# A change to a kernel

A Trainium2 kernel in raw Bass. Each change is traced through the code before it is run; then its result is given, and at the end why.

## The inputs

From the reference program:

~~~python
D_MODEL = 1024
BATCH = 1
SEQ = 512
DEPTH = 2
N_MIXERS = 4
EPS = 1e-6
Q_BLOCK = 128
D_FF = 4 * D_MODEL
DSA_HEADS = 8
DSA_HEAD_DIM = D_MODEL // DSA_HEADS
IDX_HEADS = 8
IDX_DIM = 64
TOPK_MAX = 256
DSA_IN = 3 * D_MODEL + IDX_HEADS * IDX_DIM + IDX_DIM + IDX_HEADS
CONV_WIDTH = 31
MLA_HEADS = 16
MLA_Q_LORA = 384
MLA_KV_LORA = 256
MLA_NOPE = 64
MLA_ROPE = 32
MLA_V = 64
ROPE_THETA = 10000.0
MLA_IN = MLA_Q_LORA + MLA_KV_LORA + MLA_ROPE
GDN_HEADS = 8
GDN_DK = 128
GDN_DV = 128
GDN_CONV = 4
GDN_CHUNK = 64
GDN_HK = GDN_HEADS * GDN_DK
GDN_HV = GDN_HEADS * GDN_DV
GDN_IN = 2 * GDN_HK + 2 * GDN_HV + 2 * GDN_HEADS
_first_inputs = first_inputs
_narrow_inputs = first_inputs
N_EVEN = (DEPTH + 1) // 2
N_ODD = DEPTH // 2
NORM_EPS = 1e-6
RG_WIDTH = D_MODEL
RG_HEADS = 8
RG_HEAD_DIM = RG_WIDTH // RG_HEADS
RG_CONV = 4
RG_C = 8.0
RG_CONV_LEFT = 2
SC_WIDTH = D_MODEL
SC_CONV = 3
SC_CONV_LEFT = 1
EVEN_IN = 2 * RG_WIDTH + 4 * SC_WIDTH
EVEN_MIX = RG_WIDTH + SC_WIDTH
def setup_inputs(seed=0):
    out = dict(first_inputs(seed))
    for name, value in second_inputs(seed + 1).items():
        if name != "x":
            out[name + "_2"] = value
    return out
def setup_inputs(seed=0):
    import zlib
    import numpy as np
    out = dict(_drawn_inputs(seed))
    spreads = {}
    factors = {'even_norm_post_2': 2.693,
     'rg_conv_b_2': 8.0,
     'rg_gate_b_2': 8.0,
     'odd_norm_post_2': 3.616,
     'gla_norm_g_2': 3.165}
    for name, (base, spread) in spreads.items():
        noise = np.random.default_rng([zlib.crc32(name.encode()), seed]).standard_normal(out[name].shape)
        drawn = base * np.exp(spread * noise) if base else spread * noise
        out[name] = __import__('jax').numpy.asarray(drawn.astype(out[name].dtype))
    for name, factor in factors.items():
        out[name] = (out[name] * factor).astype(out[name].dtype)
    return out
~~~

## The kernel

This version passes the check below. Parts that the changes do not touch are left out, as marked.

~~~python
from contextlib import ExitStack
import numpy as np
import concourse.bass as bass
from concourse import mybir
F32 = mybir.dt.float32
F32R = mybir.dt.float32r
ALU = mybir.AluOpType
ACT = mybir.ActivationFunctionType
P = 128
S = 512
T = S // P
D = 1024
KD = D // P
FF = 4 * D
# ... lines 15 to 56 left out
LOW, HIGH = [0, 1, 2, 3], [4, 5, 6, 7]
class Signal:
    def __init__(self, sem, keys, step=1):
        self.sem, self.step, self.raised = sem, step, 0
        self.keys = [k if isinstance(k, tuple) else (k,) for k in keys]
        self.value = {k: step * (i + 1) for i, k in enumerate(self.keys)}
    def at(self, *key):
        return self.sem, self.value[key]
    def last(self):
        return self.sem, self.step * len(self.keys)
    def up(self, *key):
        assert self.keys[self.raised] == key, (self.keys[self.raised], key)
        self.raised += 1
        return self.sem, self.step
# ... lines 71 to 79 left out
        self.engine, self.seen = engine, {}
    def wait_ge(self, sem, value):
        if self.seen.get(id(sem), 0) < value:
            self.seen[id(sem)] = value
            self.engine.wait_ge(sem, value)
# ... lines 85 to 87 left out
def weight_units(a):
    units = []
    def add(name, src, cols, k0, k1, per=None):
# ... lines 91 to 102 left out
    add("idx", dsa_in, [(3 * D + HEADS * IDX_DIM, IDX_DIM + HEADS)], 0, KD, KD)
    for name, c in (("qi", 3 * D), ("v0", 2 * D), ("v1", 2 * D + 512), ("q0", 0), ("k0", D), ("q1", 512),
                    ("k1", D + 512)):
# ... lines 106 to 109 left out
    for g in range(KD):
        add(f"pw1{g}", a["conv_w_pw1"][0], [(g * P, P), (D + g * P, P)], 0, KD)
# ... lines 112 to 115 left out
    for name, c in (("xa0", 0), ("gc0", 4 * D), ("xb0", 2 * D), ("gb0", 3 * D), ("zb0", 5 * D),
                    ("xa1", 512), ("gc1", 4 * D + 512), ("xb1", 2 * D + 512), ("gb1", 3 * D + 512),
                    ("zb1", 5 * D + 512), ("za0", D), ("za1", D + 512)):
        add(name, even_in, [(c, 512)], 0, KD)
    for name, n, k in (("eout_b0", 0, KD), ("eout_a0", 0, 0), ("eout_a1", 1, 0), ("eout_b1", 1, KD)):
# ... lines 121 to 123 left out
    add("lr", odd_in, [(3 * D, 2 * GLA_RANK)], 0, KD, KD)
    for name, c in (("gk", 512), ("gr0", 2 * D), ("gv0", D), ("gv1", D + 512), ("gr1", 2 * D + 512)):
# ... lines 126 to 129 left out
def product_banks():
    banks = {"idx": LOW, "qi": HIGH, "v0": LOW, "v1": HIGH, "q0": LOW, "k0": HIGH, "q1": LOW, "k1": LOW,
             "dsa_out0": LOW, "dsa_out1": HIGH, "pw20": HIGH, "pw21": LOW}
    for layer, (one, two) in enumerate(((LOW, HIGH), (HIGH, LOW))):
# ... lines 134 to 140 left out
    for i, name in enumerate(("xa0", "gc0", "xb0", "gb0", "zb0", "xa1", "gc1", "xb1", "gb1", "zb1", "za0", "za1",
                              "eout0", "eout1", "gq", "lr", "gk")):
        banks[name] = LOW if i % 2 else HIGH
    for name in ("gr0", "gv0", "gv1", "gr1", "oout0"):
        banks[name] = LOW
    banks["oout1"] = HIGH
# ... lines 147 to 165 left out
def build(nc, a, out):
    ctx = ExitStack()
    with ctx:
# ... lines 169 to 173 left out
        BANKS = product_banks()
        def sb(name, shape, dt=F32, scope=ctx):
            return scope.enter_context(nc.sbuf_tensor(name, shape, dt))
        H = sb("residual", [P, T, D])
# ... lines 178 to 184 left out
        gain_row = sb("gain_row", [P, D])
# ... lines 186 to 192 left out
        bank = [ctx.enter_context(nc.psum_tensor(f"bank{i}", [P, 512], F32)) for i in range(8)]
        with ExitStack() as scope:
            vT = sb("v_tok", [P, T, D], scope=scope)
# ... lines 196 to 221 left out
        with ExitStack() as scope:
# ... lines 223 to 226 left out
            with ExitStack() as taps_scope:
                diag = sb("conv_diag", [P, sum(len(v) for v in PE_TAPS.values()), P], scope=taps_scope)
                gate = [sb(f"conv_gate{i}", [P, S], scope=taps_scope) for i in range(2)]
                part = [sb(f"conv_product{i}", [P, S], scope=taps_scope) for i in range(3)]
            CH = sb("conv_hi", [P, KD, S], F32R, scope=scope)
            CL = sb("conv_lo", [P, KD, S], F32R, scope=scope)
        with ExitStack() as scope:
# ... lines 234 to 237 left out
            R = sb("rg_r", [P, 4, S], scope=scope)
            I = sb("rg_i", [P, 4, S], scope=scope)
# ... lines 240 to 250 left out
        with ExitStack() as scope:
            gq = sb("gla_q", [P, GLA_HEADS, S], scope=scope)
            gk = sb("gla_k", [P, GLA_HEADS, S], scope=scope)
            gv = sb("gla_v", [P, T, D], scope=scope)
            gr = sb("gla_r", [P, T, D], scope=scope)
# ... lines 256 to 277 left out
        POST = [[R, I], [gq, gk]]
        GAINS = [lambda k: V("mix_g0", k), lambda k: V("mlp_g0", k), lambda k: V("mix_g1", k),
                 lambda k: V("mlp_g1", k), lambda k: final_even[:, k:k + 1], lambda k: V("odd_g", k)]
        def stat(n, c, t=None):
            return norm_stat[:, n, c, :] if t is None else norm_stat[:, n, c, t:t + 1]
        def half_of(t, n):
            return H[:, t, n * 512:(n + 1) * 512]
# ... lines 285 to 287 left out
        def by_rows(u, ap):
            return ap.rearrange("p (k n) -> p k n", k=units[u].per)
        TAP_SUM = [bank[2], bank[3]]
        TAP_BANK = {6: 6, 7: 7}
        MEAN_BANK, VAR_BANK, ROOT_BANK = 0, 1, 2
        SILU_BANKS = [3, 0, 1]
        def conv_part(part_no):
            return (slice(0, S // 2), slice(S // 2, S), slice(0, S))[part_no]
        flat_spare = spare[:, :, :].rearrange("p t n -> p (t n)")
        def chunks(ap):
            return ap.rearrange("p (c n) -> p c n", n=CHUNK)
        def signal(name, keys, step=1):
            return Signal(ctx.enter_context(nc.semaphore(name)), keys, step)
        def pairs(m, n):
            return [(i, j) for i in range(m) for j in range(n)]
        con_in = signal("con_landed", ["turning"], 16)
        con2_in = signal("con2_landed", ["rest"], 16)
        vec_in = signal("vec_landed", ["all"], 16)
        x_in = [signal(f"x_landed{q}", ["x"], 16) for q in range(4)]
        row_in = signal("gain_row_landed", ["b_pw2", "final_g", "even_post", "odd_post"], 16)
        raw_in = [signal(f"raw_landed{i}", [(u, p) for u in every_unit[i::RAW] for p in range(len(units[u].parts))], 16)
                  for i in range(RAW)]
# ... lines 310 to 316 stand in the diff
        def done(name):
            return used.at(UNITS[name][-1])
        gains = signal("gains_made", ["final_even"])
        eps_set = signal("eps_set", ["eps"])
        turned = signal("x_turned", pairs(6, KD))
        x_hi = signal("x_hi_rounded", pairs(6, KD))
        x_lo = signal("x_lo_split", pairs(6, KD))
        updated = signal("residual_updated", [(n, h, t) for n in (1, 2, 3, 4) for h in range(2) for t in range(T)])
        down_added = signal("down_added", [(l, n, t) for l in range(2) for n in range(2) for t in range(T)])
        squared = signal("residual_squared", [(n, h, t) for n in range(6) for h in range(2) for t in range(T)])
        stat_sum = signal("squares_summed", range(6))
        stat_root = signal("root_taken", range(6))
        rstd = signal("rstd_made", range(6))
        row_diag = signal("row_diagonals", [0, 1, 2, 4])
        row_mm = signal("row_product", [0, 1, 2, 4])
        row = signal("row_copied", range(5))
        index_act = signal("index_key_act", ["narrow", "root", "hi"])
        index_dve = signal("index_key_dve", ["scaled", "variance", "normalised", "gained", "lo"])
        index_pe = signal("index_key_turned", ["narrow", "ki"])
        qi_hi = signal("qi_hi_rounded", range(HEADS))
        qi_lo = signal("qi_lo_split", range(HEADS))
        scored = signal("scores_made", SCORES)
# ... lines 339 to 405 left out
        gb_out = signal("gb_multiplied", GJ)
        gb_row = signal("gb_scaled", GJ)
        zb_in = signal("zb_scaled", GJ)
        zb_silu = signal("zb_silu", GJ)
        yb_mul = signal("yb_multiplied", GJ)
        yb_hi = signal("yb_hi_rounded", GJ)
        yb_lo = signal("yb_lo_split", GJ)
        za_in = signal("za_scaled", GJ)
        za_silu = signal("za_silu", GJ)
        ya_mul = signal("ya_multiplied", GJ)
        ya_hi = signal("ya_hi_rounded", GJ)
        ya_lo = signal("ya_lo_split", GJ)
        POST_KEYS = [(l, n, t) for l in range(2) for n in range(2) for t in range(T)]
        post_sq = signal("post_squared", POST_KEYS)
        post_taken = signal("post_gained", POST_KEYS)
        post_sum = signal("post_summed", pairs(2, T))
        post_root = signal("post_root", pairs(2, T))
        post_rstd = signal("post_rstd", pairs(2, T))
        even_tile = signal("even_tile_product", range(T - 1))
        odd_tile = signal("odd_tile_product", range(T - 1))
        post_scaled = signal("post_scaled", [0, 1])
# ... lines 427 to 432 stand in the diff
            if n == 0:
                return x_in[2 * half + 1].at("x")
            if n == 5:
                return post_at(0, t, half)
            return updated.at(n, half, t)
        q_gla = signal("gla_q_scaled", range(4))
        k_gla = signal("gla_k_scaled", range(4))
        wg_zero = signal("wg_zeroed", ["zero"])
        lr_out = signal("lr_scaled", ["lr"])
        z_mm = signal("z_product", HEAD_DIRS)
        z_in = signal("z_biased", HEAD_DIRS)
        z_ln = signal("z_ln", HEAD_DIRS)
        g_out = signal("g_made", HEAD_DIRS)
        r_silu = signal("gr_silu", pairs(2, T))
        gv_out = signal("gv_copied", pairs(2, T))
        g_cum = signal("g_cumulated", HEAD_DIRS)
        e1_out = signal("e1_exp", HEAD_DIRS)
        e2_out = signal("e2_exp", HEAD_DIRS)
        g_left = signal("g_left", HEAD_DIRS)
        g_exp = signal("g_left_exp", HEAD_DIRS)
        q_dec = signal("q_decayed", HEAD_DIRS)
        k_dec = signal("k_decayed", HEAD_DIRS)
        k_left = signal("k_left", HEAD_DIRS)
        intra_mm = signal("intra_product", HEAD_DIRS)
        k_turned = signal("k_turned", HEAD_DIRS)
        intra_out = signal("intra_masked", HEAD_DIRS)
        intra_sum = signal("intra_summed", range(GLA_HEADS))
        kst_out = signal("k_turned_copied", HEAD_DIRS)
        st_mm = signal("state_product", [(h, q, d) for h in range(GLA_HEADS) for q in range(2) for d in range(2)])
        st_out = signal("state_made", [(h, d, n + 1) for h in range(GLA_HEADS) for q in range(2) for d in range(2)
                                       for n in quad_steps(q)])
        o_mm = signal("head_product", HEAD_TILES)
        o_sq = signal("head_squared", HEAD_TILES)
        o_root = signal("head_root", HEAD_TILES)
        y_out = signal("head_scaled", HEAD_TILES)
        y_turned = signal("y_turned", range(KD))
        y_hi = signal("y_hi_rounded", range(KD))
        y_lo = signal("y_lo_split", range(KD))
        own_act, own_dve = Own(ctx.enter_context(nc.semaphore("act_own"))), Own(ctx.enter_context(nc.semaphore("dve_own")))
        block = ctx.enter_context(nc.Block())
# ... lines 473 to 482 stand in the diff
                e.matmul(o, sh, ml, start=False, stop=False)
                m = e.matmul(o, sl, mh, start=False, stop=last)
                if end is not None:
                    m.then_inc(*end)
            def by_features(name, x, ready, first=True, last=True):
                xh, xl = x
                k = 0
                for u in UNITS[name]:
                    per, cols = units[u].per, units[u].cols
                    wh, wl = (by_rows(u, ap) for ap in ring(u)[1:])
                    for kk in range(per):
                        yield k
                        if kk == 0:
                            w.wait_ge(*w_lo.at(u))
                        w.wait_ge(*ready(k))
                        n = (cols + P - 1) // P
                        for j, b in enumerate(BANKS[name][:n]):
                            m = min(P, cols - j * P)
                            if first and k == 0:
                                empty(b)
                            at = slice(j * P, j * P + m)
                            end = used.up(u) if kk == per - 1 and j == n - 1 else None
                            trio(bank[b][0:m, :], first and k == 0, last and k == KD - 1,
                                 (wh[:, kk, at], wl[:, kk, at]), (xh[:, k, :], xl[:, k, :]), end)
                        k += 1
            def by_tokens(name, banks, x, ready, first=True, last=True):
                xh, xl = x
                k, rows = 0, len(UNITS[name]) * units[UNITS[name][0]].per
                for u in UNITS[name]:
                    per, cols = units[u].per, units[u].cols
                    wh, wl = (by_rows(u, ap) for ap in ring(u)[1:])
                    for kk in range(per):
# ... lines 515 to 517 left out
                        for t, b in enumerate(banks):
# ... lines 519 to 521 left out
                            at = slice(t * P, (t + 1) * P)
                            end = used.up(u) if kk == per - 1 and t == T - 1 else None
                            trio(bank[b][:, 0:cols], first and k == 0, last and k == rows - 1,
                                 (xh[:, k, at], xl[:, k, at]), (wh[:, kk, :], wl[:, kk, :]), end)
                        k += 1
            def tile_by_tile(name, banks, x, ready, tile_sig, first):
                xh, xl = x
                for t, b in enumerate(banks):
# ... lines 530 to 532 left out
                    for u in UNITS[name]:
# ... lines 534 to 536 left out
                        for kk in range(per):
                            w.wait_ge(*ready(k, t))
                            at = slice(t * P, (t + 1) * P)
# ... lines 540 to 548 left out
            def turn_x(n, k, b):
                empty(b)
                w.wait_ge(*con_in.last())
                for t in range(T):
                    w.wait_ge(*tile_marks(n, k // 4, t))
                    m = e.transpose(bank[b][:, t * P:(t + 1) * P], H[:, t, k * P:(k + 1) * P], ident)
# ... lines 555 to 562 left out
            for k in range(KD):
                for t in range(T):
                    w.wait_ge(*con_in.last())
                    w.wait_ge(*x_in[k // 2].last())
                    m = e.transpose(bank[k][:, t * P:(t + 1) * P], H[:, t, k * P:(k + 1) * P], ident)
# ... lines 568 to 720 left out
            for n, k in enumerate(MEAN_ORDER):
# ... lines 722 to 768 left out
                    free[BANKS[f"xb{g}"][j]] = xb_out.at(g, j)
                for k in by_features(f"gb{g}", X, x4):
                    if 3 <= k <= 6:
                        gate_products(g, 1, WJ[2 * k - 6:2 * k - 4], other(BANKS[f"gb{g}"]))
                for j in range(4):
                    free[BANKS[f"gb{g}"][j]] = gb_out.at(g, j)
                for k in by_features(f"zb{g}", X, x4):
                    pass
                for j in range(4):
                    free[BANKS[f"zb{g}"][j]] = zb_in.at(g, j)
            for g in range(2):
                for k in by_features(f"za{g}", X, x4):
                    pass
                for j in range(4):
                    free[BANKS[f"za{g}"][j]] = za_in.at(g, j)
            YB = (YBH, YBL)
            def yb_ready(k, t):
                return yb_lo.at(k // 4, k % 4)
            def ya_ready(k, t):
                return ya_lo.at(k // 4, k % 4)
            for k in by_tokens("eout_b0", BANKS["eout0"], YB, yb_ready, True, False):
                pass
# ... lines 791 to 797 stand in the diff
                for k, b in enumerate(other(BANKS["eout1"])):
                    empty(b)
                    w.wait_ge(*post_at(0, t, 0))
                    m = e.transpose(bank[b][:, t * P:(t + 1) * P], H[:, t, k * P:(k + 1) * P], ident)
                    if t == T - 1:
# ... lines 803 to 809 stand in the diff
            def x5(k, t=0):
                return x_lo.at(5, k)
            for k in by_features("gq", X, x5):
                if k in (1, 2):
                    for kk in (2 + 2 * k, 3 + 2 * k):
                        turn_x(5, kk, LOW[kk % 4])
                elif k == 4:
                    make_row(4, LOW[0])
            for j in range(4):
                free[HIGH[j]] = q_gla.at(j)
            for k in by_features("lr", X, x5):
                pass
            free[0] = lr_out.at("lr")
            def z_product(h, d, banks):
                b = banks[(2 * h + d) % 4]
                empty(b)
                w.wait_ge(*wg_in.last())
                w.wait_ge(*lr_out.at("lr"))
                wz = stt[0:2 * GLA_RANK, d, h // 2, (h % 2) * P:(h % 2 + 1) * P]
                e.matmul(bank[b][:, :], wz, lrT, start=True, stop=True).then_inc(*z_mm.up(h, d))
                free[b] = z_in.at(h, d)
            for k in by_features("gk", X, x5):
# ... lines 832 to 840 left out
            def intra(h, d):
# ... lines 842 to 845 left out
                for t in range(T):
                    at = slice(t * P, (t + 1) * P)
# ... lines 848 to 852 left out
                for t in range(T):
                    at = slice(t * P, (t + 1) * P)
# ... lines 855 to 933 left out
            for k in by_tokens("oout0", LOW, X, lambda k, t: y_lo.at(k)):
# ... lines 935 to 955 left out
            for t in range(T):
                free[LOW[t]] = post_taken.at(1, 0, t)
            for t in tile_by_tile("oout1", HIGH, X, lambda k, t: y_lo.at(k), odd_tile, True):
                free[HIGH[t]] = post_taken.at(1, 1, t)
        @block.scalar
        def scalar_program(e):
# ... lines 962 to 981 left out
            def round_x(n, k, b, x_free):
                w.wait_ge(*turned.at(n, k))
                w.wait_ge(*gains.last())
                if x_free is not None:
                    w.wait_ge(*x_free)
                e.activation(XH[:, k, :], bank[b][:, :], ACT.Copy, scale=GAINS[n](k)).then_inc(*x_hi.up(n, k))
            def add_squares(n, half):
                for t in range(T):
                    w.wait_ge(*tile_marks(n, half, t))
                    square_into(half_of(t, half), stat(n, half, t), squared, n, half, t)
            def square_into(src, total, sig, *key):
                junk = spare[:, 0:src.shape[-1] // P, :].rearrange("p t n -> p (t n)")
                if spare_free[0] is not None:
                    w.wait_ge(*spare_free[0])
                e.activation(junk, src, ACT.Square, accum_out=total).then_inc(*sig.up(*key))
                spare_free[0] = sig.at(*key)
            def take_root(n):
                w.wait_ge(*eps_set.last())
                w.wait_ge(*stat_sum.at(n))
                e.activation(stat(n, 2), stat(n, 2), ACT.Sqrt, bias=epsc[:, 0:1],
                             scale=1.0 / D).then_inc(*stat_root.up(n))
            def copy_row(i, b, dst):
                w.wait_ge(*row_mm.at(i))
                e.activation(dst[:, :], bank[b][:, :], ACT.Copy, scale=float(D)).then_inc(*row.up(i))
# ... lines 1006 to 1027 left out
            for j, b in enumerate(HIGH):
# ... lines 1029 to 1041 left out
            def copy_v(n, banks):
                w.wait_ge(*done(f"v{n}"))
                w.wait_ge(*rstd.at(0))
                for t, b in enumerate(banks):
# ... lines 1046 to 1058 left out
            for j, b in enumerate(LOW):
# ... lines 1060 to 1087 left out
            for j, b in enumerate(LOW):
# ... lines 1089 to 1139 left out
            def make_diag():
                k, i = diag_due.pop(0)
                w.wait_ge(*con_in.last())
                e.activation(diag[:, DIAGS.index((k, i)), :], ident, ACT.Copy,
                             scale=V("dw_w", k * CONV_W + i)).then_inc(*diag_out.up(k, i))
            def tap_product():
# ... lines 1146 to 1154 left out
                e.activation(part[products[0] % 3][:, :], src, ACT.Copy, scale=weight).then_inc(*part_out.up(k, i))
# ... lines 1156 to 1185 left out
            for n, k in enumerate(MEAN_ORDER):
# ... lines 1187 to 1224 left out
            def decays(g, d):
                w.wait_ge(*coef_out.last())
# ... lines 1227 to 1246 left out
            for g in range(2):
                for k in stream(f"xa{g}"):
# ... lines 1249 to 1253 left out
                    elif g == 0 and k == 5:
                        for t in range(T):
                            w.wait_ge(*h_scaled.at(t))
                            for n in range(2):
                                square_into(half_of(t, n), stat(4, 4 + n, t), h_squared, t, n)
                    elif g == 0 and k == 6:
                        w.wait_ge(*h_sum.last())
                        e.activation(stat(4, 6), stat(4, 6), ACT.Sqrt, bias=epsc[:, 0:1],
                                     scale=1.0 / D).then_inc(*h_root.up("root"))
# ... lines 1263 to 1266 left out
                for k in stream(f"gc{g}"):
                    if g == 0 and k == 1:
                        w.wait_ge(*vec_in.last())
# ... lines 1270 to 1296 left out
                    if i >= 1:
                        w.wait_ge(*yb_mul.at(g, i - 1))
                        e.activation(YBH[:, 4 * g + i - 1, :], sc[:, i - 1, :], ACT.Copy).then_inc(*yb_hi.up(g, i - 1))
            for g in range(2):
                for k in stream(f"za{g}"):
                    pass
                split_to(UNITS[f"za{g}"][-1] + 1 + RING)
                for j in range(4):
                    if j in (1, 3):
                        split_to(UNITS[f"za{g}"][-1] + 1 + RING + (j + 1) // 2)
                    w.wait_ge(*za_in.at(g, j))
                    e.activation(silu[j % 2][:, :], silu[j % 2][:, :], ACT.Silu).then_inc(*za_silu.up(g, j))
            w.wait_ge(*done("za1"))
            for k in range(KD):
                w.wait_ge(*ya_mul.at(k // 4, k % 4))
                e.activation(XH[:, k, :], ya[:, k, :], ACT.Copy).then_inc(*ya_hi.up(k // 4, k % 4))
            e.preload_act_table_set("sqrt_and_others")
            def post_square(layer, n, t, b, mark):
                w.wait_ge(*mark)
                square_into(bank[b][:, :], stat(4 + layer, 4 + n, t), post_sq, layer, n, t)
            def post_rest(layer, t):
                w.wait_ge(*post_sum.at(layer, t))
# ... lines 1319 to 1325 stand in the diff
            for k in stream("eout_b0"):
                pass
            for k in stream("eout_a0"):
                pass
            for k in stream("eout_a1"):
                if 1 <= k <= 4:
                    post_square(0, 0, k - 1, BANKS["eout0"][k - 1], done("eout_a0"))
            split_to(UNITS["eout_b1"][0] + RING)
            for t in range(T):
                if t == T - 1:
                    split_to(UNITS["gq"][0] + 2)
                post_square(0, 1, t, BANKS["eout1"][t], done("eout_b1") if t == T - 1 else even_tile.at(t))
                post_rest(0, t)
            for k in range(4):
                round_x(5, k, other(BANKS["eout1"])[k], done("eout_a1"))
            split_to(UNITS["gq"][0] + RING)
            add_squares(5, 0)
            add_squares(5, 1)
            for k in stream("gq"):
                if k in (1, 2):
                    for kk in (2 + 2 * k, 3 + 2 * k):
                        round_x(5, kk, LOW[kk % 4], done("eout_a1"))
# ... lines 1348 to 1367 left out
            def silu_r(n, banks):
                w.wait_ge(*done(f"gr{n}"))
                for t, b in enumerate(banks):
                    e.activation(gr[:, t, n * 512:(n + 1) * 512], bank[b][:, :], ACT.Silu,
                                 scale=stat(5, 2, t)).then_inc(*r_silu.up(n, t))
            def copy_gv(n, banks):
                w.wait_ge(*done(f"gv{n}"))
                for t, b in enumerate(banks):
# ... lines 1376 to 1383 left out
            def exps(h, d):
                i, g = h % 2, G[:, d, h, :]
                w.wait_ge(*g_cum.at(h, d))
                w.wait_ge(*(o_mm.at(h - 2, T - 1) if h >= 2 else g_out.last()))
# ... lines 1388 to 1391 left out
            def copy_kst(h, d):
                w.wait_ge(*k_turned.at(h, d))
                w.wait_ge(*(o_mm.at(h - 1, T - 1) if h else z_mm.last()))
# ... lines 1395 to 1438 left out
            for k in stream("oout0"):
# ... lines 1440 to 1461 left out
            for t in range(T):
                post_square(1, 0, t, LOW[t], done("oout0"))
            for t in range(T):
                post_square(1, 1, t, HIGH[t], done("oout1") if t == T - 1 else odd_tile.at(t))
                post_rest(1, t)
        @block.vector
        def vector_program(e):
# ... lines 1469 to 1481 left out
            def diagonals(i, column):
                w.wait_ge(*con_in.last())
# ... lines 1484 to 1486 left out
            def by_row(i, dst, b, made, sig, *key):
                w.wait_ge(*made)
# ... lines 1489 to 1493 left out
            w.wait_ge(*vec_in.last())
# ... lines 1495 to 1502 left out
            for i, at in enumerate((slice(IDX_DIM, P), slice(0, IDX_DIM))):
# ... lines 1504 to 1531 left out
            for i, at in enumerate((slice(0, IDX_DIM), slice(IDX_DIM, P))):
                m = e.tensor_tensor(kiL[i][at, :], kiT[at, :], kiH[at, :].bitcast(F32), ALU.subtract)
            m.then_inc(*index_dve.up("lo"))
            for j, b in enumerate(HIGH):
# ... lines 1536 to 1540 left out
            w.wait_ge(*con2_in.last())
# ... lines 1542 to 1565 left out
            for j, b in enumerate(HIGH):
                by_row(0, kT[:, j, :], b, done("k0"), k_out, j)
            def attention_step(i):
# ... lines 1569 to 1582 left out
                if i < len(ATTENTION):
                    h, t = ATTENTION[i]
                    n, p, top, total = (t + 1) * P, prob[i % 4], att[:, i % 4, 0:1], att[:, i % 4, 1:2]
# ... lines 1586 to 1596 left out
                    w.wait_ge(*own_dve.after(e.reciprocal(total, total)))
                    e.tensor_scalar(p[:, 0:n], p[:, 0:n], total, None, ALU.mult).then_inc(*prob_out.up(h, t))
            for i in range(14):
                attention_step(i)
            for j, b in enumerate(LOW):
# ... lines 1602 to 1604 left out
            def add_tiles(banks, made, sig, *key, n, scale=None, also=None):
                w.wait_ge(*made)
                if scale is not None:
                    w.wait_ge(*squared_rstd[scale])
                for t, b in enumerate(banks):
                    if also is not None:
                        w.wait_ge(*also.at(n, t))
                    hh = half_of(t, n)
                    if scale is None:
                        m = e.tensor_tensor(hh, bank[b][:, :], hh, ALU.add)
                    else:
                        m = e.scalar_tensor_tensor(out=hh, in0=bank[b][:, :], scalar=stat(scale, 3, t), in1=hh,
# ... lines 1617 to 1661 left out
            def tap():
                side = turn[0] % 2
                if lanes[side] is None and jobs:
                    k, taps = jobs.pop(0)
                    lanes[side] = (k, list(taps))
                if lanes[side] is None:
                    side = 1 - side
                    if lanes[side] is None:
# ... lines 1670 to 1672 left out
                i, total = taps.pop(0), TAP_SUM[side][:, :]
                src, weight = cu[:, k, i:i + S], V("dw_w", k * CONV_W + i)
                w.wait_ge(*u_out.at(k))
                if lane_mark[side] is not None:
                    w.wait_ge(*lane_mark[side])
                if i == 0:
                    m = e.tensor_scalar(total, src, weight, V("dw_b", k), ALU.mult, ALU.add)
                elif k == 0 and i == 1:
                    m = e.tensor_scalar(total, src, weight, None, ALU.mult)
                else:
                    dst = total if taps or (k == 0 and i % 2) else cc[:, k, :]
                    m = e.scalar_tensor_tensor(out=dst, in0=src, scalar=weight, in1=total, op0=ALU.mult, op1=ALU.add)
# ... lines 1685 to 1729 left out
            w.wait_ge(*var_root.last())
# ... lines 1731 to 1753 left out
            def long_conv(g, short_conv):
# ... lines 1755 to 1759 left out
                for j, b in enumerate(BANKS[f"xa{g}"]):
# ... lines 1761 to 1771 left out
            def make_coef():
                w.wait_ge(*lam_abs.last())
# ... lines 1774 to 1809 left out
            for g in range(2):
                if g == 0:
# ... lines 1812 to 1816 left out
                    for t in range(T):
                        e.scalar_tensor_tensor(out=H[:, t, :], in0=H[:, t, :], scalar=stat(4, 2, t), in1=gain_row[:, :],
                                               op0=ALU.mult, op1=ALU.mult).then_inc(*h_scaled.up(t))
                    w.wait_ge(*h_squared.last())
                    e.tensor_tensor(stat(4, 6), stat(4, 4), stat(4, 5), ALU.add).then_inc(*h_sum.up("sum"))
                    w.wait_ge(*h_root.last())
# ... lines 1823 to 1831 left out
                for j, b in enumerate(BANKS[f"gc{g}"]):
# ... lines 1833 to 1840 left out
                for j, b in enumerate(BANKS[f"xb{g}"]):
# ... lines 1842 to 1858 left out
                for j, b in enumerate(BANKS[f"gb{g}"]):
# ... lines 1860 to 1876 left out
                        e.tensor_tensor(sc[:, j, :], sc[:, j, :], silu[j % 2][:, :],
                                        ALU.mult).then_inc(*yb_mul.up(g, j))
                    if i >= 2:
                        j = i - 2
                        w.wait_ge(*yb_hi.at(g, j))
                        e.tensor_tensor(YBL[:, 4 * g + j, :], sc[:, j, :], YBH[:, 4 * g + j, :].bitcast(F32),
                                        ALU.subtract).then_inc(*yb_lo.up(g, j))
            for g in range(2):
                for i in range(4 + 1):
                    if i < 4:
                        if i >= 2 or g:
                            w.wait_ge(*(ya_mul.at(g, i - 2) if i >= 2 else ya_mul.at(0, i + 2)))
                        else:
                            w.wait_ge(*yb_mul.at(1, i + 2))
                        by_row(2, silu[i % 2][:, :], BANKS[f"za{g}"][i], done(f"za{g}"), za_in, g, i)
                    if i >= 1:
                        j = i - 1
                        w.wait_ge(*za_silu.at(g, j))
                        w.wait_ge(*scanned.at(g, 1, j))
                        e.tensor_tensor(ya[:, 4 * g + j, :], ya[:, 4 * g + j, :], silu[j % 2][:, :],
                                        ALU.mult).then_inc(*ya_mul.up(g, j))
            for k in range(KD):
# ... lines 1899 to 1911 stand in the diff
                e.reciprocal(total, total).then_inc(*post_rstd.up(layer, t))
                w.wait_ge(*post_rstd.at(layer, t))
                w.wait_ge(*post_taken.at(layer, 1, t))
                for n in range(2):
                    if (t, n) != (T - 1, 1):
# ... lines 1917 to 1926 stand in the diff
            for k in range(4, KD):
                split_x(5, k, LOW[k % 4])
            take_rstd(5)
            diagonals(4, stat(5, 2))
            for j, b in enumerate(HIGH):
                by_row(4, gq[:, j, :], b, done("gq"), q_gla, j)
            e.memset(wg, 0.0).then_inc(*wg_zero.up("zero"))
            by_row(4, lrT, 0, done("lr"), lr_out, "lr")
            def z_log(h, d, b):
                z = G[:, d, h, :]
                w.wait_ge(*z_mm.at(h, d))
                e.tensor_scalar(z, bank[b][:, :], V("gla_b", d * GLA_HEADS + h), None, ALU.add).then_inc(*z_in.up(h, d))
                w.wait_ge(*z_ln.at(h, d))
                w.wait_ge(*own_dve.after(e.scalar_tensor_tensor(out=z, in0=z, scalar=0.0, in1=z_tmp[d][:, :], op0=ALU.min,
                                                                op1=ALU.subtract)))
                e.tensor_scalar(z, z, 1.0 / GLA_NORM, None, ALU.mult).then_inc(*g_out.up(h, d))
            for i, (h, d) in enumerate(HEAD_DIRS[:5]):
                z_log(h, d, LOW[i % 4])
            for j, b in enumerate(HIGH):
                by_row(4, gk[:, j, :], b, done("gk"), k_gla, j)
            for i, (h, d) in enumerate(HEAD_DIRS[5:]):
                z_log(h, d, HIGH[(i + 5) % 4])
            r_gained, decay_kept = {}, {}
            def gain_r(n):
                w.wait_ge(*head_in.last())
# ... lines 1952 to 1985 left out
            def states(h, q, d):
                i, order, pair = h % 2, chunk_order(d), (4, 5) if (q + d) % 2 == 0 else (6, 7)
                w.wait_ge(*st_mm.at(h, q, d))
                w.wait_ge(*(o_mm.at(h - 1, T - 1) if h else z_mm.last()))
# ... lines 1990 to 2029 left out
            decays(2, 1)
            for t in range(T):
                head_out(1, t)
            intra(2, 0)
            intra(2, 1)
            quads(2, 0)
            quads(2, 1)
            gain_r(1)
            for k in range(4):
                split_y(k)
            decays(3, 0)
            decays(3, 1)
            for t in range(T):
                head_out(2, t)
            split_y(4)
            split_y(5)
            intra(3, 0)
            intra(3, 1)
            quads(3, 0)
            quads(3, 1)
            for t in range(T):
                head_out(3, t)
# ... lines 2052 to 2060 stand in the diff
            w = Waits(e)
            split = [0]
            def split_to(n):
                while split[0] < min(n, len(units)):
                    u = split[0]
                    src, hi, lo = ring(u)
                    w.wait_ge(*raw_in[u % RAW].at(u, len(units[u].parts) - 1))
                    w.wait_ge(*w_hi.at(u))
                    e.tensor_tensor(lo, src, hi.bitcast(F32), ALU.subtract).then_inc(*w_lo.up(u))
                    split[0] += 1
            def ahead_of(name, rows=None):
                k = 0
                for u in UNITS[name]:
                    if rows is None or k < rows:
                        split_to(u + AHEAD)
                    k += units[u].per
            split_to(3)
            ahead_of("idx")
            ahead_of("qi")
            def mask(t):
                c = bias[:, t, t * P:(t + 1) * P]
                w.wait_ge(*score_added.at(t, HEADS - 1))
# ... lines 2083 to 2100 left out
            def add_product():
# ... lines 2102 to 2109 left out
                e.tensor_tensor(cc[:, k, :], cc[:, k, :], part[added[0] % 3][:, :],
# ... lines 2111 to 2122 left out
                due += [(g, i) for i in POOL_TAPS.get(g, [])]
            split_to(UNITS["pw20"][0] + RING)
            while due:
                add_product()
            def add_bias(n):
                w.wait_ge(*row_in.at("b_pw2"))
                for t in range(T):
                    e.tensor_tensor(half_of(t, n), half_of(t, n), gain_row[:, n * 512:(n + 1) * 512],
                                    ALU.add).then_inc(*bias_added.up(n, t))
            add_bias(0)
            add_bias(1)
            ahead_of("pw20")
            ahead_of("pw21")
            mlp(1)
            for g in range(2):
                for name in ("xa", "gc", "xb", "gb"):
                    ahead_of(f"{name}{g}")
                w.wait_ge(*row.at(2))
                for j in range(4):
                    w.wait_ge(*gb_out.at(g, j))
                    e.tensor_tensor(sc[:, j, :], sc[:, j, :], rrow[:, :], ALU.mult).then_inc(*gb_row.up(g, j))
                ahead_of(f"zb{g}")
# ... lines 2145 to 2153 stand in the diff
            split_to(UNITS["gq"][0] + RING)
            split_to(len(units))
            post_last(1)
        @block.sync
        def sync_program(e):
            w = Waits(e)
            loaded = [0]
            def load_to(n):
                while loaded[0] < min(n, len(units)):
                    u = loaded[0]
                    dst = by_rows(u, ring(u)[0])
                    if u >= RAW:
                        w.wait_ge(*w_lo.at(u - RAW))
                    at = 0
                    for p, src in enumerate(units[u].parts):
                        n_cols = src.shape[2]
                        e.dma_start(dst[:, :, at:at + n_cols], src).then_inc(*raw_in[u % RAW].up(u, p))
                        at += n_cols
                    loaded[0] += 1
            def up_to(name):
                load_to(UNITS[name][-1] + AHEAD + RAW)
            x_src = a["x"].rearrange("b (t p) d -> p (b t) d", p=P)
            def load_x(q):
                at = slice(q * D // 4, (q + 1) * D // 4)
                e.dma_start(H[:, :, at], x_src[:, :, at]).then_inc(*x_in[q].up("x"))
# ... lines 2179 to 2197 left out
                                ).then_inc(*gates_in.up(g, d, which))
            up_to("xa0")
            w.wait_ge(*updated.at(4, 1, T - 1))
            load_gates(0, 0)
            w.wait_ge(*h_squared.last())
            load_gain_row("even_post")
            load_to(UNITS["xb0"][1] + AHEAD + RAW)
            w.wait_ge(*gate_mm.at(0, 0, 1, 3))
            load_gates(0, 1)
            up_to("zb0")
            w.wait_ge(*gate_mm.at(0, 1, 1, 3))
            load_gates(1, 0)
            load_to(UNITS["xb1"][1] + AHEAD + RAW)
            w.wait_ge(*gate_mm.at(1, 0, 1, 3))
            load_gates(1, 1)
            up_to("gq")
            w.wait_ge(*wg_zero.last())
            e.dma_start(head_g[:, :], a["gla_norm_g"].partition_broadcast(P)).then_inc(*head_in.up("row"))
            w.wait_ge(*post_taken.at(0, 1, T - 1))
            load_gain_row("odd_post")
            for d in range(2):
# ... lines 2219 to 2228 stand in the diff
    same = (i[:, None] // CHUNK) == (i[None, :] // CHUNK)
    parts = {
        "ident": np.eye(P),
        "mean": np.full((P, P), 1.0 / D),
        "fwd_mask": same & (i[None, :] >= i[:, None]),
        "bwd_mask": same & (i[None, :] <= i[:, None]),
        "causal": np.where(i[None, :] <= i[:, None], 0.0, -BIG),
        "fwd_keep": np.tile((np.arange(S) % CHUNK != 0)[None], (P, 1)),
        "bwd_keep": np.tile((np.arange(S) % CHUNK != CHUNK - 1)[None], (P, 1)),
    }
    return np.concatenate([parts[n].astype(np.float32) for n, _ in CON_SIZES], axis=1)
def columns(x):
    return np.ascontiguousarray(np.asarray(x).reshape(-1, P).T)
def taps(w):
    w = np.asarray(w)
    return np.ascontiguousarray(w.reshape(w.shape[0], -1, P).transpose(2, 1, 0)).reshape(P, -1)
def kernel(**inputs):
    import concourse.bacc as bacc
    from concourse.bass_utils import run_bass_kernel_spmd
    x = {k: np.asarray(v) for k, v in inputs.items()}
    vectors = {
# ... lines 2250 to 2277 left out
    out = nc.dram_tensor("out", (1, S, D), F32, kind="ExternalOutput").ap()
# ... lines 2279 to 2281 left out
~~~

## The check

Each version is built for the chip and then run in the instruction-level simulator with its race detector on. The run must end, and the outputs must be finite and agree with the reference within bounds. A version can fail by a data race, a semaphore race, a deadlock, NaN or inf, wrong values, a read of memory that it has not written, or a refusal by the build. The simulator fills memory that was never written with NaN and refuses most reads of bytes that still belong to an earlier tile. The race detector takes semaphore waits and drains, with what follows from them, as order. Queue order serves between TensorE's matmuls and transposes, except in the row-tile case below; on another engine it does not order a compute instruction's write after an earlier compute instruction's read, whatever the distance. It also counts as data races, when nothing orders them, two engines on one PSUM bank and 32-partition quadrant, reads included; two matmuls from different row tiles of one tiling mode into one bank and quadrant; and two Pool instructions in which different Q7 cores both read or both write the same 16 partitions, the cores being counted from each operand's start partition. A wait on an engine's compute instruction covers its earlier compute instructions. Most reads of SBUF or PSUM bytes last written under another tensor's name are refused, padding included.

## Change 1, to the kernel above

~~~diff
--- before.py
+++ after.py
@@ -310,7 +310,7 @@
         gates_in = signal("gate_w_landed", [(g, d, which) for g in range(2) for d in range(2) for which in range(2)], 16)
         wg_in = signal("wg_landed", [0, 1], 16)
         head_in = signal("head_gain_landed", ["row"], 16)
-        out_in = signal("out_landed", range(T), 16)
+        out_in = signal("out_landed", range(T + 2), 16)
         w_hi = signal("w_hi_rounded", every_unit)
         w_lo = signal("w_lo_split", every_unit)
         used = signal("w_used", every_unit)
@@ -427,6 +427,7 @@
         post_add = signal("post_added", [(l, t, n) for l in range(2) for t in range(T) for n in range(2)
                                          if (t, n) != (T - 1, 1)])
         post_add_pool = signal("post_added_pool", [0, 1])
+        tail_added = signal("tail_added", ["dve"])
         def post_at(layer, t, n):
             return post_add_pool.at(layer) if (t, n) == (T - 1, 1) else post_add.at(layer, t, n)
         def tile_marks(n, half, t):
@@ -473,10 +474,12 @@
         @block.tensor
         def tensor_program(e):
             w = Waits(e)
-            free = [None] * 8
+            free, squared_from = [None] * 8, [None] * 8
             def empty(b):
                 if free[b] is not None:
                     w.wait_ge(*free[b])
+                if squared_from[b] is not None:
+                    w.wait_ge(*squared_from[b])
             def trio(o, first, last, stationary, moving, end=None):
                 (sh, sl), (mh, ml) = stationary, moving
                 e.matmul(o, sh, mh, start=first, stop=False)
@@ -791,7 +794,7 @@
             for k in by_tokens("eout_a0", BANKS["eout0"], X, ya_ready, False, True):
                 pass
             for t in range(T):
-                free[BANKS["eout0"][t]] = post_taken.at(0, 0, t)
+                free[BANKS["eout0"][t]], squared_from[BANKS["eout0"][t]] = post_taken.at(0, 0, t), post_sq.at(0, 0, t)
             for k in by_tokens("eout_a1", BANKS["eout1"], X, ya_ready, True, False):
                 pass
             def turn_tile(t):
@@ -803,7 +806,7 @@
                         m.then_inc(*turned.up(5, k))
                         free[b] = x_lo.at(5, k)
             for t in tile_by_tile("eout_b1", BANKS["eout1"], YB, yb_ready, even_tile, False):
-                free[BANKS["eout1"][t]] = post_taken.at(0, 1, t)
+                free[BANKS["eout1"][t]], squared_from[BANKS["eout1"][t]] = post_taken.at(0, 1, t), post_sq.at(0, 1, t)
                 if t:
                     turn_tile(t - 1)
             turn_tile(T - 1)
@@ -1319,7 +1322,7 @@
                 e.activation(stat(4 + layer, 6, t), stat(4 + layer, 6, t), ACT.Sqrt, bias=epsc[:, 0:1],
                              scale=1.0 / D).then_inc(*post_root.up(layer, t))
                 if t == T - 1:
-                    z = POST[layer][1][:, t, :]
+                    z = POST[layer][1][:, t, 256 * layer:]
                     w.wait_ge(*post_rstd.at(layer, t))
                     w.wait_ge(*post_taken.at(layer, 1, t))
                     e.activation(z, z, ACT.Copy, scale=stat(4 + layer, 6, t)).then_inc(*post_scaled.up(layer))
@@ -1899,13 +1902,15 @@
                 w.wait_ge(*ya_hi.at(k // 4, k % 4))
                 e.tensor_tensor(XL[:, k, :], ya[:, k, :], XH[:, k, :].bitcast(F32),
                                 ALU.subtract).then_inc(*ya_lo.up(k // 4, k % 4))
-            def post_take(layer, n, t, b):
-                w.wait_ge(*post_sq.at(layer, n, t))
+            def post_take(layer, n, t, b, made):
+                w.wait_ge(*made)
                 w.wait_ge(*row_in.at(("even_post", "odd_post")[layer]))
                 e.tensor_tensor(POST[layer][n][:, t, :], bank[b][:, :], gain_row[:, n * 512:(n + 1) * 512],
                                 ALU.mult).then_inc(*post_taken.up(layer, n, t))
             def post_finish(layer, t):
                 total = stat(4 + layer, 6, t)
+                w.wait_ge(*post_sq.at(layer, 0, t))
+                w.wait_ge(*post_sq.at(layer, 1, t))
                 e.tensor_tensor(total, stat(4 + layer, 4, t), stat(4 + layer, 5, t),
                                 ALU.add).then_inc(*post_sum.up(layer, t))
                 w.wait_ge(*post_root.at(layer, t))
@@ -1917,10 +1922,14 @@
                         hh = half_of(t, n)
                         e.scalar_tensor_tensor(out=hh, in0=POST[layer][n][:, t, :], scalar=total, in1=hh, op0=ALU.mult,
                                                op1=ALU.add).then_inc(*post_add.up(layer, t, n))
-            for t in range(T):
-                post_take(0, 0, t, BANKS["eout0"][t])
-            for t in range(T):
-                post_take(0, 1, t, BANKS["eout1"][t])
+                    elif layer:
+                        hh = half_of(t, n)[:, 0:256]
+                        e.scalar_tensor_tensor(out=hh, in0=POST[layer][n][:, t, 0:256], scalar=total, in1=hh, op0=ALU.mult,
+                                               op1=ALU.add).then_inc(*tail_added.up("dve"))
+            for t in range(T):
+                post_take(0, 0, t, BANKS["eout0"][t], done("eout_a0"))
+            for t in range(T):
+                post_take(0, 1, t, BANKS["eout1"][t], done("eout_b1") if t == T - 1 else even_tile.at(t))
                 post_finish(0, t)
             for k in range(4):
                 split_x(5, k, other(BANKS["eout1"])[k])
@@ -2052,9 +2061,9 @@
             split_y(6)
             split_y(7)
             for t in range(T):
-                post_take(1, 0, t, LOW[t])
-            for t in range(T):
-                post_take(1, 1, t, HIGH[t])
+                post_take(1, 0, t, LOW[t], done("oout0"))
+            for t in range(T):
+                post_take(1, 1, t, HIGH[t], done("oout1") if t == T - 1 else odd_tile.at(t))
                 post_finish(1, t)
         @block.gpsimd
         def gpsimd_program(e):
@@ -2145,9 +2154,9 @@
             for name in ("za0", "za1", "eout_b0", "eout_a0", "eout_a1"):
                 ahead_of(name)
             def post_last(layer):
-                hh = half_of(T - 1, 1)
+                hh = half_of(T - 1, 1)[:, 256 * layer:]
                 w.wait_ge(*post_scaled.at(layer))
-                e.tensor_tensor(hh, hh, POST[layer][1][:, T - 1, :], ALU.add).then_inc(*post_add_pool.up(layer))
+                e.tensor_tensor(hh, hh, POST[layer][1][:, T - 1, 256 * layer:], ALU.add).then_inc(*post_add_pool.up(layer))
             split_to(UNITS["eout_b1"][0] + RING)
             split_to(UNITS["gq"][0] + 2)
             post_last(0)
@@ -2219,10 +2228,14 @@
                 e.dma_start(stt[d * GLA_RANK:(d + 1) * GLA_RANK, d, 0:2, :],
                             a["gla_w_gate_lr_2"][0, d].rearrange("r (c n) -> r c n", n=GLA_DV)).then_inc(*wg_in.up(d))
             load_to(len(units))
-            for t in range(T):
+            for t in range(T - 1):
                 w.wait_ge(*post_at(1, t, 0))
                 w.wait_ge(*post_at(1, t, 1))
                 e.dma_start(out[0, t * P:(t + 1) * P, :], H[:, t, :]).then_inc(*out_in.up(t))
+            for part, (at, made) in enumerate(((slice(0, 512), post_at(1, T - 1, 0)), (slice(512, 768), tail_added.last()),
+                                               (slice(768, D), post_at(1, T - 1, 1)))):
+                w.wait_ge(*made)
+                e.dma_start(out[0, (T - 1) * P:, at], H[:, T - 1, at]).then_inc(*out_in.up(T - 1 + part))
             w.wait_ge(*out_in.last())
 def constants():
     i = np.arange(P)
~~~

### Trace

1. Hunks in order.
 - `out_in` gets `range(T + 2)`, six keys.
 - New semaphore `tail_added`, one key, `"dve"`.
 - `squared_from`, eight entries, is added to the tensor program; `empty(b)` waits on it as well as on `free[b]`.
 - After `eout_a0`, and inside the `eout_b1` loop, `squared_from` gets `post_sq.at(0, n, t)`.
 - `post_rest`: ScalarE scales `POST[layer][1][:, t, 256 * layer:]`, so 256 columns in layer 1.
 - `post_take` takes a `made` mark in place of `post_sq.at(layer, n, t)`; `post_finish` now waits on both `post_sq` marks.
 - `post_finish`: an `elif layer` branch adds columns 0:256 of the last half on VectorE.
 - The calls of `post_take` pass `done("eout_a0")`, `even_tile`/`done("eout_b1")`, `done("oout0")`, `odd_tile`/`done("oout1")`.
 - `post_last`: Pool adds from column `256 * layer` on.
 - Output DMAs: three whole tiles, then three pieces of tile 3.

2. `out_in` count. `range(T - 1)` raises keys 0, 1, 2; the pieces raise `T - 1 + part`, which is 3, 4, 5. Those are six keys in order, each with an increment of 16, and `out_in.last()` is 96. The `assert` in `up` holds and the final wait can be met.

3. `tail_added`. Does `up("dve")` run exactly once? The condition `(t, n) != (T - 1, 1)` fails only for t=3, n=1, and `elif layer` drops layer 0. One increment, value 1, is waited for by SP through `tail_added.last()`. `post_add` excludes (3,1) in its key list, so its order is unchanged.

4. Split of the tail. Half 1 of tile 3 is H columns 512:1024. VectorE's `[:, 0:256]` is 512:768; Pool's `[:, 256:]` is 768:1024. The DMA slices are 0:512, 512:768 and 768:1024, guarded by `post_at(1, 3, 0)`, `tail_added` and `post_add_pool.at(1)` in turn. ScalarE rescales in place columns 256:512 of `POST[1][1][:, 3, :]`, while VectorE reads 0:256, unscaled, and applies `total` itself. The bytes are disjoint and each column is scaled once. In layer 0, `256 * layer` is 0 and the old full width remains. The VectorE read of `gk` columns follows `w.wait_ge(*post_taken.at(layer, 1, t))`, so the product is landed; `total` is covered by `post_rstd`.

5. `squared_from` on TensorE. By the `enumerate` in `product_banks`, `eout0` is index 12, so HIGH, and `eout1` is index 13, so LOW. After `eout_a0`, banks 4 to 7 carry `post_taken.at(0, 0, t)` and `post_sq.at(0, 0, t)`. `turn_tile` calls `empty(b)` on HIGH: the transpose waits for both readers. Could that close a cycle? ScalarE raises `post_sq(0, 0, *)` in `stream("eout_a1")` at k 1 to 4, behind `done("eout_a0")`, which TensorE passes before any `turn_tile`. No cycle appears there. Old marks left in `squared_from` later are already met.

6. `post_finish` waits `post_sq.at(layer, 0, t)` and `(layer, 1, t)` before the sum of columns 4 and 5 of the statistic. ScalarE raises (0,1,t) before `post_rest(0, t)`, which then waits on `post_sum`. VectorE at t=0: take, wait for the squares, sum; ScalarE: square, wait for the sum, root. They alternate without a cycle. The accumulators are therefore read only after they are written.

7. Now the moved read in `post_take`. Before, VectorE read `bank[b][:, :]` after `w.wait_ge(*post_sq.at(layer, n, t))`, the mark of ScalarE's `e.activation(junk, src, ACT.Square, accum_out=total)` with `src` the same `bank[b][:, :]`. That wait was what kept the two readers apart. The removed wait is replaced by `made`. Is there another order between the two reads?
 First trip, layer 0, n=0, t=0, bank 4: ScalarE calls `post_square(0, 0, 0, BANKS["eout0"][0], done("eout_a0"))`, which waits for `done("eout_a0")` and the earlier use of `spare`. VectorE calls `post_take(0, 0, 0, 4, done("eout_a0"))`, which waits for the same mark and for `row_in.at("even_post")`. `row_in` is a DMA of the gain row, issued after `h_squared`, much earlier, and is not raised by the square. Neither instruction waits on the other.

8. Could an earlier VectorE wait cover it? The preceding VectorE work is `ya_lo`, behind `ya_hi` at k up to 7; ScalarE raises these before its `post_square` calls. That orders earlier ScalarE work before VectorE, not the squares. In the other direction, `post_square` waits on no `post_taken`; its only other wait is `spare_free[0]`, the mark of the earlier use of `spare`. `stream("eout_a1")` has left-out lines, but its job as seen is splitting weights, gated on raw loads and used units. TensorE raises for `eout_a1` products in LOW do not depend on `post_taken(0, 0, *)` before `turn_tile`. So t=0 in bank 4 stays unordered on the printed lines.

9. Middle trip, n=0, t=2, bank 6: the square comes at k=3 of `eout_a1`, the take follows directly in VectorE's queue. Same openness. Second half, t=1, bank 1: ScalarE waits `even_tile.at(1)`, VectorE waits `even_tile.at(1)`; both start on one mark. VectorE has passed `post_finish(0, 0)`, which waits `post_root(0, 0)`, so it comes behind ScalarE's root of tile 0, but the square of tile 1 comes after that root. Unordered again. Last trip t=3: both wait `done("eout_b1")`. Layer 1 repeats this with `done("oout0")` and `odd_tile`.

10. Does a pair of reads count? Both cover all 128 partitions of one bank. The Trainium skill's page on PSUM says that ScalarE and VectorE on the same bank and quadrant at once collide, read against read included, and asks for semaphores by bank and quadrant. The check counts reads likewise. The suspicion stands as a bank conflict.

11. Weighing. The counts, the split of the tail, the output pieces and the TensorE waits all close. The two PSUM readers per tile have lost their only order, in all sixteen pairs, the first being bank 4 after `eout_a0`. Nothing earlier in the program is altered in effect, and the build has no visible reason to refuse. The forecast is a data race reported on the `eout0` banks between ScalarE's square and VectorE's gain product.

Verdict before the run: it fails with a data race (chance of passing: 3 in 100).

### Result

The version failed with a data race.

~~~text
PsumBankConflict: PSUM bank conflict (core 0): DVE READ(bank4) and the earlier Activation READ(bank4) both use PSUM bank 4, partitions 0-31, and nothing orders them: the earlier instruction is Activation instruction #847 and engine DVE is only synchronized with Activation instructions through #842.
Prior Instruction I-10546 : ACT Activation out=[dt.float32@spare_set:[[512, 128], [1, 512]], dt.float32@norm_stats_set+144:[[192, 128], [1, 1]]] in=[dt.float32@bank4_set:[[512, 128], [1, 512]], 0, 1, 0] func=ActivationFunctionType.Square  update:S[post_squared]++1
Current Instruction I-13027 : DVE TensorTensor wait:S[gain_row_landed]>=48 out=[dt.float32@rg_r_set:[[2048, 128], [1, 512]]] in=[dt.float32@bank4_set:[[512, 128], [1, 512]], dt.float32@gain_row_set:[[1024, 128], [1, 512]]] op=AluOpType.mult  update:S[post_gained]++1
~~~

## Trying a fix

Step 7 found it: Activation #847, raising `post_squared`, is the square of bank 4; VectorE's `post_gained` product knows Activation only through #842. All sixteen pairs share `post_square` and `post_take`, so one wait there on `post_taken` orders every pair, keeping the early take.

~~~diff
--- before.py
+++ after.py
@@ -1316,4 +1316,5 @@
             e.preload_act_table_set("sqrt_and_others")
             def post_square(layer, n, t, b, mark):
+                w.wait_ge(*post_taken.at(layer, n, t))
                 w.wait_ge(*mark)
                 square_into(bank[b][:, :], stat(4 + layer, 4 + n, t), post_sq, layer, n, t)
~~~

Each square now follows the product that reads the same bank, and `squared_from` keeps TensorE off until the square ends. The takes wait only for `made` and the gain row, and `post_finish` waits for squares after its take, so no printed cycle appears. The signal counts stay the same. The remaining risk is a left-out ScalarE line on which a take depends, or a second race behind this one. Chance of passing: 88 in 100.

The patched version passed the check.

The run confirms that the patched version passes; it was not run on a chip. The patch cures the fault: all sixteen squares now follow the gain product on their bank. VectorE's early product and the split tail stay, while the overlap of square and product is given up. The `mark` wait in `post_square` is now redundant, because `post_take` waits for the same mark. That nothing left out closes a cycle was a guess in the forecast; the run met none.

## Why change 1 failed

The rule is that two engines must not use one PSUM bank and quadrant at once, reads included. It comes from the Trainium skill's page on PSUM and from the check. Before the change, `w.wait_ge(*post_sq.at(layer, n, t))` in `post_take` protected these reads.

A chip's results can be wrong whenever the two streams overlap: the PSUM page measured ScalarE read with VectorE read raising `PSUM_COLLISION`, with mostly wrong data. Whether they overlap here is not run.

The trace in hindsight. The forecast before the first run was right, and by the real cause. Step 7 decided it, by quoting the removed wait and asking what else orders the two reads; step 8 looked for cover in the earlier VectorE waits, and step 10 settled that a pair of reads counts. The recounts hold: `eout0` at index 12 gives HIGH, so bank 4; six `out_in` keys give 96; 2 x 2 x 4 makes sixteen pairs. Step 8 guessed at the left-out body of `stream` ("its job as seen is splitting weights"); the result settles that nothing in it orders this first pair. The other fifteen pairs were not run to a report. No second fault showed: the patched version keeps the counts, the tail split and the output pieces as the change made them, and it passes.

To carry over. When a wait on one PSUM reader is replaced by a wait on the bank's producer, look for another order between that reader and the second engine reading the same bank and quadrant. Waits placed after the second read, or before the bank's next write, do not separate the two reads. Either reader may go first, as long as the other waits for it.
